# A change to a kernel

A Trainium2 kernel in raw Bass. Each change is traced through the code before it is run; then its result is given, and at the end why.

## The inputs

From the reference program:

~~~python
D_MODEL = 1024
BATCH = 1
SEQ = 512
DEPTH = 2
GRID_W = 64
CTX_LEN = 256
NORM_EPS = 1e-6
NA_HEADS = 8
NA_HEAD_DIM = 64
NA_WIDTH = NA_HEADS * NA_HEAD_DIM
NA_MAX_ROWS = 8
NA_COLS = 16
HY_WIDTH = D_MODEL - NA_WIDTH
HY_ORDER = 2
HY_SHORT = 3
HY_EMB = 33
HY_BANDS = (HY_EMB - 1) // 2
HY_FFN = 64
HY_MIN_DECAY = math.log(1e-2) / 1.5
HY_MAX_DECAY = math.log(1e-2) / 0.3
EVEN_IN = 3 * NA_WIDTH + (HY_ORDER + 1) * HY_WIDTH
RW_HEAD = 64
RW_HEADS = D_MODEL // RW_HEAD
RW_DECAY_LORA = 64
RW_AAA_LORA = 64
RW_GATE_LORA = 160
RW_GN_EPS = 64e-5
FFN_HIDDEN = -(-8 * D_MODEL // (3 * 256)) * 256
N_EVEN = (DEPTH + 1) // 2
N_ODD = DEPTH // 2
kernel_name = 'hybrid_natten_hyena_rwkv7_dit'
~~~

The reference program's inputs, by name, type and shape:

~~~text
x: float32 [1, 512, 1024]
c: float32 [1, 1024]
ctx: float32 [1, 256, 1024]
c_ctx: float32 [1024]
mod_w: float32 [2, 1024, 6144]
mod_b: float32 [2, 6144]
norm_g: float32 [2, 4, 1024]
ffn_w1: float32 [2, 1024, 2816]
ffn_w3: float32 [2, 1024, 2816]
ffn_w2: float32 [2, 2816, 1024]
mix_w_in: float32 [1, 1024, 3072]
mix_w_out: float32 [1, 1024, 1024]
na_rpb: float32 [1, 8, 15, 31]
hy_short_w: float32 [1, 3, 1536]
hy_short_b: float32 [1, 1536]
hy_pos_w1: float32 [1, 33, 64]
hy_pos_b1: float32 [1, 64]
hy_pos_w2: float32 [1, 64, 64]
hy_pos_b2: float32 [1, 64]
hy_pos_w3: float32 [1, 64, 2048]
hy_sin_freq: float32 [1, 64]
hy_skip: float32 [1, 2, 512]
rw_mu: float32 [1, 6, 1024]
rw_w_rkv: float32 [1, 3, 1024, 1024]
rw_w_o: float32 [1, 1024, 1024]
rw_w0: float32 [1, 2, 1024]
rw_w1: float32 [1, 2, 1024, 64]
rw_w2: float32 [1, 2, 64, 1024]
rw_a0: float32 [1, 2, 1024]
rw_a1: float32 [1, 2, 1024, 64]
rw_a2: float32 [1, 2, 64, 1024]
rw_g1: float32 [1, 1024, 160]
rw_g2: float32 [1, 160, 1024]
rw_k_k: float32 [1, 1024]
rw_k_a: float32 [1, 1024]
rw_r_k: float32 [1, 2, 16, 64]
rw_ln_w: float32 [1, 1024]
rw_ln_b: float32 [1, 1024]
~~~

## The kernel

This version passes the check below. Parts that the changes do not touch are left out, as marked.

~~~python
import concourse.bass as bass
from concourse import mybir
from contextlib import ExitStack
import numpy as np
import math
F32 = mybir.dt.float32
F32R = mybir.dt.float32r
ALU = mybir.AluOpType
ACT = mybir.ActivationFunctionType
AX_X = mybir.AxisListType.X
D = 1024
L = 512
C = 256
T = L + C
CT = D // 128
F = 2816
FT = F // 128
HALF = T // 2
GRID = 64
ROWS = L // GRID
# ... lines 21 to 27 left out
CH = 64
DLORA = 64
GLORA = 160
EPS = 1e-6
GN_EPS = 64e-5
PI = math.pi
SLOTS = 4
SLOT_K = 11
# ... lines 36 to 47 left out
        back = m.reshape(2, n // 2, 2, n // 256, 128).transpose(4, 0, 2, 3, 1) / n
# ... lines 49 to 55 left out
        halves = np.concatenate([np.arange(0, n, 2), np.arange(1, n, 2)])
# ... lines 57 to 60 left out
    lo, hi = math.log(1e-2) / 1.5, math.log(1e-2) / 0.3
# ... lines 62 to 77 left out
def hybrid_dit_kernel(nc, a, out):
    ctx = ExitStack()
    with ctx:
        def sb(name, shape, dt=F32):
            return ctx.enter_context(nc.sbuf_tensor(name, shape, dt))
        def sem(name):
            return ctx.enter_context(nc.semaphore(name))
        PS = ctx.enter_context(nc.psum_tensor("PS", [128, 8, 512], F32))
        NROWS = (80, 96, 104, 80)
        PBASE = (0, 80, 176, 280)
        with ExitStack() as places:
            XR, HR, YR, PR, WRR, TMPR = (places.enter_context(nc.sbuf_tensor(name, shape, F32R)) for name, shape in (
# ... lines 90 to 95 left out
        X = sb("X", [128, CT, T])
        Hraw = sb("Hraw", [128, CT * HP])
        H = Hraw[:, 0:CT * T].rearrange("p (c t) -> p c t", c=CT)
        Hpad = Hraw[:, :].rearrange("p (c t) -> p c t", c=CT)
        Y = sb("Y", [128, CT, T])
        Yf = Y[:, :, :].rearrange("p c t -> p (c t)")
        P = sb("P", [128, 24, T])
        Pf = P[:, :, :].rearrange("p c t -> p (c t)")
        WR = sb("WR", [128, SLOTS, SLOT_K, 128])
        WRf = WR[:, :, :, :].rearrange("p s k m -> p (s k m)")
        TMPN = 9624
        TMP = sb("TMP", [128, TMPN])
        ident = sb("ident", [128, 128])
        ones = sb("ones", [128, 128])
        PC = sb("PC", [128, sum(NROWS)])
        modT = sb("modT", [128, 2, 48, 2])
        DER = sb("DER", [128, 2, 4, 2, 8])
        small = sb("small", [128, 64])
        CS = sb("CS", [128, CT, 32])
        EXTRA = sb("extra", [128, 2304])
        hyc = sb("hyc", [128, 1264])
# ... lines 117 to 123 left out
        def col(k):
            return PC[:, k:k + 1]
# ... lines 126 to 128 left out
        SW_COL, SB_COL, SKIP_COL, MU_COL = (PBASE[2] + x for x in (0, 36, 48, 56))
        W0_COL, A0_COL, KK_COL, KA_COL, RK_COL, LNW_COL, LNB_COL = (PBASE[3] + x for x in (0, 16, 32, 40, 48, 64, 72))
        def halves(bank, n=T):
            if n == T:
                return PS[:, bank:bank + 2, 0:HALF]
            return PS[:, bank, 0:n]
        def as_halves(ap, n=T):
            return ap.rearrange("p (h t) -> p h t", h=2) if n == T else ap
        def segs(n=T):
            return ((0, L, 0), (L, T, 1)) if n == T else ((0, L, 0),)
# ... lines 139 to 150 left out
        w_full = [sem(f"w_full{s}") for s in range(SLOTS)]
        slots_used = sem("slots_used")
        sq_ready = sem("sq_ready")
        sq_used = sem("sq_used")
        root_ready = sem("root_ready")
        rstd_ready = sem("rstd_ready")
        scaled = sem("scaled")
        normed = sem("normed")
# ... lines 159 to 164 left out
        SQ, ROOT, SCL, GATE, _ = carve(TMP, [2 * T, T, 2 * T, 2 * T, 0])
        SQ = SQ.rearrange("p (s t) -> p s t", s=2)
        SCL = SCL.rearrange("p (s t) -> p s t", s=2)
        GATE = GATE.rearrange("p (s t) -> p s t", s=2)
# ... lines 169 to 178 left out
        def dense_load(sp, d, first=False):
# ... lines 180 to 197 left out
        H_R = HR[:, 0:CT * T].rearrange("p (c t) -> p c t", c=CT)
        WH = TMPR[:, 7 * T:7 * T + SLOTS * 1024].rearrange("p (s k m) -> p s k m", s=SLOTS, m=128)
        weights_hi = sem("weights_hi")
        weights_split = sem("weights_split")
        input_hi = sem("input_hi")
        input_split = sem("input_split")
        def split_weights_pool(pool, d, before):
            with pool.Fori(0, d.groups) as i:
                for s in range(SLOTS):
                    pool.wait_ge(w_full[s], 16 * (i + d.base + 1))
                    pool.sem_inc(passed, 1)
                    raw, hi, lo = WR[:, s, 0:CT, :], WH[:, s], WRR[:, s, 0:CT, :]
                    nc.gpsimd.tensor_copy(hi, raw).then_inc(weights_hi, 1)
                    pool.wait_ge(weights_hi, before + 4 * i + s + 1)
                    nc.gpsimd.tensor_tensor(lo, raw, hi.bitcast(F32), ALU.subtract).then_inc(weights_split, 1)
        def split_slots_pool(pool, base, slots, before):
            for t in range(slots):
                s = t % SLOTS
                pool.wait_ge(w_full[s], 16 * (base + t // SLOTS + 1))
                raw, hi, lo = WR[:, s, 0:CT, :], WH[:, s], WRR[:, s, 0:CT, :]
# ... lines 218 to 238 stand in the diff
                    u = s if d.kind == "plain" else s // 2
                    bank = 2 * s if d.kind != "long" else 4 * u
                    begins = d.kind != "long" or s % 2 == 0
                    ends = d.kind != "long" or s % 2 == 1
                    if d.kind == "plain" or s % 2 == 0:
                        pe.wait_ge(d.unit_free, d.units * i + u + 1)
                    pe.wait_ge(w_full[s], 16 * (i + d.base + 1))
                    k0, kn = (SLOT_K * (s % 2), SLOT_K) if d.kind == "long" else (0, CT)
                    for k in range(kn):
                        if ready and s == 0:
                            pe.wait_ge(ready[0], ready[1] + k + 1)
                        for h0, h1, b in (((0, HALF, 0), (HALF, T, 1)) if d.n == T else ((0, L, 0),)):
                            last = nc.tensor.matmul(
                                PS[:, bank + b, 0:h1 - h0], WR[:, s, k, :], d.rhs(k0 + k)[:, h0:h1],
                                start=begins and k == 0, stop=ends and k == kn - 1)
                    last.then_inc(slots_used, 1)
        def dense_evict_act(act, d):
            if d.kind != "gate":
                act.sem_inc(d.unit_free, d.units)
            with act.Fori(0, d.groups) as i:
                for u in range(d.units):
                    last_slot = u if d.kind == "plain" else (2 * u if d.kind == "gate" else 2 * u + 1)
                    bank = 2 * u if d.kind == "plain" else 4 * u
                    act.wait_ge(slots_used, 4 * d.base + 4 * i + last_slot + 1)
                    if d.kind == "gate":
                        nc.scalar.activation(as_halves(GATE[:, u, 0:d.n], d.n), halves(bank, d.n), ACT.Silu)\
                          .then_inc(silu_ready, 1)
                    else:
                        act.wait_ge(consts_in, CONST_DMAS)
                        dst = d.dest[:, bass.ds(d.units * i + u, 1), 0:d.n].rearrange("p a t -> p (a t)")
                        nc.scalar.activation(as_halves(dst, d.n), halves(bank, d.n), ACT.Copy)\
                          .then_inc(d.unit_free, 1)
        def gate_evict_dve(v, d, silu_base):
            v.sem_inc(d.unit_free, d.units)
            with v.Fori(0, d.groups) as i:
                for u in range(2):
                    v.wait_ge(slots_used, 4 * d.base + 4 * i + 2 * u + 2)
                    v.wait_ge(silu_ready, silu_base + 2 * i + u + 1)
                    dst = d.dest[:, bass.ds(2 * i + u, 1), 0:d.n].rearrange("p a t -> p (a t)")
                    nc.vector.tensor_tensor(as_halves(dst, d.n), as_halves(GATE[:, u, 0:d.n], d.n),
# ... lines 279 to 318 stand in the diff
                if residual is not None:
                    v.wait_ge(scaled, q * CT + t + 1)
                    l, k = residual
                    for s0, s1, w in segs(n):
                        last = nc.vector.scalar_tensor_tensor(
                            X[:, t, s0:s1], SCL[:, t % 2, s0:s1], DER[:, l, k, w, t:t + 1], X[:, t, s0:s1],
                            ALU.mult, ALU.add)
# ... lines 326 to 331 stand in the diff
                act.wait_ge(normed, NORMED_BASE[q] + t + 1)
                nc.scalar.activation(hi(t), raw(t), ACT.Copy).then_inc(input_hi, 1)
            for t in range(CT):
                if split and t:
                    upper(t - 1)
                act.wait_ge(scaled, q * CT + t + 1)
                for s0, s1, w in segs(n):
                    j = (0 if k == 0 else 24) + t
                    last = nc.scalar.activation(dest(t, s0, s1), SCL[:, t % 2, s0:s1], ACT.Identity,
                                                bias=modT[:, l, j, w:w + 1], scale=DER[:, l, k, w, t:t + 1])
                last.then_inc(normed, 1)
            if split:
                upper(CT - 1)
        NORMED_BASE = {0: 0, 2: 8, 4: 16, 6: 24}
        hid_hi = sem("hid_hi")
        hid_split = sem("hid_split")
        down_mm = sem("down_mm")
        down_evicted = sem("down_evicted")
# ... lines 350 to 364 left out
        def down_pe(pe, d, before):
            for t in range(FT):
                part, first = t // d.part_slots, t % d.part_slots * d.per_slot
                hi, lo = (x[:, t % SLOTS].rearrange("p k m -> p (k m)") for x in (WH, WRR[:, :, 0:CT, :]))
# ... lines 369 to 386 left out
            pe.sem_inc(slots_used, 2)
        def down_act(act, d):
            def out(m):
                part, at = m // d.tiles, m % d.tiles
                if at < d.tiles - 1:
                    act.wait_ge(down_mm, d.mm_before + part * (d.tiles - 1) + at + 1)
                else:
                    act.wait_ge(slots_used, 4 * d.base + d.part_slots * (part + 1))
                nc.scalar.activation(as_halves(d.dest[:, m, 0:d.n], d.n), halves(2 * at if d.n == T else at, d.n), ACT.Copy)                  .then_inc(down_evicted, 1)
            for q in range(d.parts * FT):
                if q < 4:
                    act.wait_ge(slots_used, 4 * d.base)
                else:
                    act.wait_ge(slots_used, 4 * d.base + (q - 4) // d.per_slot + 1)
                if q < FT:
                    act.wait_ge(d.gate.unit_free, d.gate.units + q + 1)
# ... lines 403 to 408 stand in the diff
        def down_dve(v, d):
            for q in range(d.parts * FT):
# ... lines 411 to 416 stand in the diff
            def start(self, i):
                assert i is None or self.k in (0, self.per), (self.k, self.per)
                self.turn, self.k = i * self.per, 0
            def link(self, ins):
                self.k += 1
                ins.then_inc(self.s, 1)
# ... lines 423 to 428 left out
        SC, PT, ST = carve(WRf, [4 * L, 4 * L, 32])
        SC = SC.rearrange("p (s t) -> p s t", s=4)
        PT = PT.rearrange("p (s k q) -> p s k q", s=4, k=4)
        ST = ST.rearrange("p (s x) -> p s x", s=4)
        VT, _ = carve(Yf, [2 * 10 * 128, 0])
        VT = VT.rearrange("p (b k c) -> p b k c", b=2, k=10)
# ... lines 435 to 474 left out
        def attn_pe(pe):
# ... lines 476 to 491 left out
            def values(i, b):
# ... lines 493 to 495 left out
                for k in VBATCH[b]:
                    src = v[:, L + 128 * (k - 8):L + 128 * (k - 8) + 128] if k >= 8 else \
# ... lines 498 to 970 left out
        def products(eng, ledger, waiter, r, f, cols):
            x, k, m = WAVE[r % 2][:, f, :, :, cols], KER[r % 2][:, f, :, :, cols], MIX[r % 2][:, f, :, cols]
            u = f"{r}.{f}"
            def at(name):
                waiter.wait_ge(ledger.sem, ledger[name + u])
            waiter.wait_ge(HDV.sem, HDV["zb" + u])
            waiter.wait_ge(HDV.sem, HDV["kb" + u])
            ledger.done(eng.tensor_tensor(m, k[:, 1], x[:, 1], ALU.mult), "bs" + u)
            at("bs")
            ledger.done(eng.tensor_tensor(k[:, 1], k[:, 1], x[:, 0], ALU.mult), "bc" + u)
            ledger.done(eng.tensor_tensor(x[:, 1], k[:, 0], x[:, 1], ALU.mult), "as" + u)
            at("bc")
            ledger.done(eng.tensor_tensor(x[:, 0], k[:, 0], x[:, 0], ALU.mult), "ac" + u)
            at("as")
            ledger.done(eng.tensor_tensor(x[:, 1], x[:, 1], k[:, 1], ALU.add), "yi" + u)
            at("ac")
            ledger.done(eng.tensor_tensor(x[:, 0], x[:, 0], m, ALU.subtract), "yr" + u)
            at("yr")
            ledger.done(eng.tensor_tensor(m[:, 0], x[:, 1, 0], x[:, 1, 1], ALU.add), "ei" + u)
            ledger.done(eng.tensor_tensor(m[:, 1], x[:, 1, 0], x[:, 1, 1], ALU.subtract), "oi" + u)
            at("oi")
            ledger.done(eng.tensor_tensor(x[:, 1, 0], x[:, 0, 0], x[:, 0, 1], ALU.add), "er" + u)
            ledger.done(eng.tensor_tensor(x[:, 1, 1], x[:, 0, 0], x[:, 0, 1], ALU.subtract), "or" + u)
# ... lines 994 to 1131 left out
        MOD_SUM, MOD_TURN = 6, 7
# ... lines 1133 to 1184 left out
        def mod_cols_dve(v, g):
# ... lines 1186 to 1190 left out
            src = PS[:, MOD_TURN, :].rearrange("p (q j r) -> p q j r", q=4, j=4)[:, :, :, 0:2]
            nc.vector.tensor_tensor(dst, src, b, ALU.add).then_inc(mod_added, 1)
            v.wait_ge(mod_added, g + 1)
            for w in range(2):
                for k in ((0,), (1,), (2, 3))[part]:
                    m = modT[:, l, 8 * (1, 2, 4, 5)[k]:8 * (1, 2, 4, 5)[k] + 8, w]
                    gain = PC[:, G_COL(l, k, 0):G_COL(l, k, 0) + 8]
                    last = nc.vector.scalar_tensor_tensor(DER[:, l, k, w, :], m, 1.0 if k % 2 == 0 else 0.0, gain,
                                                          ALU.add, ALU.mult)
# ... lines 1200 to 1206 stand in the diff
        IN_TILES = 24
        IN_UNITS = 3
# ... lines 1209 to 1218 stand in the diff
                        sp.wait_ge(normed, CT)
# ... lines 1220 to 1239 stand in the diff
                        mod_turn_pe(pe, LATE[n][0] - 1)
            mod_turn_pe(pe, NMOD - 1)
        def inproj_act(act):
            for t in range(IN_TILES):
                act.wait_ge(slots_used, t + 1)
                act.wait_ge(consts_in, CONST_DMAS)
                b = 2 * (t % IN_UNITS)
                if t < 12:
                    groups, scale = (4, CH ** -0.5) if t < 4 else (8, 1.0)
                    for r0, r1, bank in ((0, 6, 0), (6, ROWS, 1)):
                        dst = P[:, t, 0:L].rearrange("p (x r c) -> p r x c", x=groups, r=ROWS)[:, r0:r1]
                        src = PS[:, b + bank, 0:GRID * (r1 - r0)].rearrange("p (r x c) -> p r x c", r=r1 - r0, x=groups)
                        nc.scalar.activation(dst, src, ACT.Copy, scale=scale)
                    nc.scalar.activation(P[:, t, L:T], PS[:, b + 1, 128:HALF], ACT.Copy, scale=scale)\
                      .then_inc(inproj.unit_free, 1)
# ... lines 1255 to 1259 left out
        consts_set = sem("consts_set")
# ... lines 1261 to 1282 left out
        inproj = Dense("inproj", "plain", 6, 0, a["mix_w_in"], lambda k: H_R[:, k, :], P,
                       lo=lambda k: YR[:, k, :])
        outproj = Dense("outproj", "plain", 2, 6, a["mix_w_out"], lambda k: H[:, k, :], Y)
        gate0 = Dense("gate0", "gate", 11, 8, (a["ffn_w1"][0], a["ffn_w3"][0]), lambda k: H_R[:, k, :], P,
                      lo=lambda k: YR[:, k, :])
        down0 = Down(19, a["down0"], gate0, 2, Y, HR, (0, 0, 0))
        def padded(t, s0, s1, shift=0):
            at = s0 + (1 if s0 < L else 2) + shift
            return Hpad[:, t, at:at + s1 - s0]
        XX = Y
        TH, AH, GH, GH2, RAW = carve(TMP, [T, T, L, L, 2 * T])
        RAW = RAW.rearrange("p (s t) -> p s t", s=2)
        MIXES = (5, 1, 4, 3, 2, 0)
        LORA = 25
        GR = GLORA - 128
        pads_set = sem("pads_set")
        back_in = sem("back_in")
        xx_ready = sem("xx_ready")
        mix_ready = sem("mix_ready")
        lora_hid = sem("lora_hid")
        gate_hid = sem("gate_hid")
        class Projection:
            def __init__(self, n, hi, lo, at):
                self.n, self.hi, self.lo, self.at = n, hi, lo, at
        WIDE = (P[:, 0:8, :], P[:, 8:16, :])
        value = Projection(T, PR[:, 16:24, :], XR, 0)
        value.base = LORA + 1
        key = Projection(T, PR[:, 0:8, :], PR[:, 8:16, :], CT)
        recept = Projection(L, PR[:, 16:24, :], XR, 2 * CT)
        PROJECTIONS = [(w, d, m) for w, d in enumerate((value, key, recept)) for m in range(CT)]
        KEEP = EXTRA[:, 0:3 * T].rearrange("p (s t) -> p s t", s=3)
        mix_raw = sem("mix_raw")
        kept_tile = sem("kept_tile")
# ... lines 1316 to 1333 stand in the diff
            def upper(d, k):
                act.wait_ge(mix_raw, d.at + k + 1)
                if d is key and k == 0:
                    act.wait_ge(slots_used, 4 * (LORA + 1))
# ... lines 1338 to 1344 stand in the diff
                    upper((key, recept)[w], m)
                act.wait_ge(slots_used, 4 * value.base + t + 1)
                if t >= 3:
                    act.wait_ge(kept_out[t % 3], 16 * (t // 3))
                nc.scalar.activation(as_halves(KEEP[:, t % 3, 0:d.n], d.n), halves(2 * (t % SLOTS), d.n), ACT.Copy)\
                  .then_inc(kept_tile, 1)
        def mixes_sp(sp):
            g1 = a["rw_g1"][0].rearrange("(k p) r -> p k r", p=128)
            parts = [(0, WR[:, 0, 0:CT, :], g1[:, :, 0:128], w_full[0]),
                     (1, WR[:, 1, 0:CT, 0:GR], g1[:, :, 128:GLORA], w_full[1])]
# ... lines 1355 to 1358 left out
            for s, dst, src, signal in parts:
                sp.wait_ge(slots_used, 4 * (LORA - 1) + s + 1)
                sp.dma_start(dst, src).then_inc(signal, 16)
        def mixes_pe(pe):
            jobs = ((0, WIDE[0], 128, L), (1, WIDE[0], GR, L), (2, WIDE[1], 128, T), (3, WIDE[0], 128, T))
            for s, x, m, n in jobs:
                pe.wait_ge(w_full[s], 16 * (LORA + 1))
                if s >= 2:
                    pe.wait_ge(back_in, 32)
                for k in range(CT):
                    pe.wait_ge(mix_ready, 8 * max(s - 1, 0) + k + 1)
                    for h0, h1, b in (((0, HALF, 0), (HALF, T, 1)) if n == T else ((0, L, 0),)):
                        last = nc.tensor.matmul(PS[0:m, 2 * s + b, 0:h1 - h0], WR[:, s, k, 0:m], x[:, k, h0:h1],
                                                start=k == 0, stop=k == CT - 1)
                last.then_inc(slots_used, 1)
        def mixes_act(act):
            u = 4 * LORA
            act.wait_ge(slots_used, u + 1)
# ... lines 1377 to 1399 stand in the diff
                    v.wait_ge(slots_used, 4 * LORA + 2)
                    v.wait_ge(lora_hid, 2)
                    nc.vector.tensor_scalar(GH, GH, 0.5, 0.5, ALU.mult, ALU.add).then_inc(gate_hid, 1)
                    nc.vector.tensor_scalar(GH2[0:GR, :], GH2[0:GR, :], 0.5, 0.5, ALU.mult, ALU.add)\
                      .then_inc(gate_hid, 1)
                if d is value:
                    v.wait_ge(x_kept, 16)
                elif d is key:
# ... lines 1408 to 1414 stand in the diff
                    for s0, s1, _ in segs(L if mu in (0, 5) else T):
# ... lines 1416 to 1425 stand in the diff
        NX = NCH
        BK = 16
        NBLK = NX * 2 * (TC // BK)
# ... lines 1429 to 2114 left out
        inproj.done = IN_TILES
        ZH, ZL = PR[:, 0:CT, 0:L], PR[:, CT:2 * CT, 0:L]
        SPLIT_MIXOUT, SPLIT_GATE1 = 2 * CT + 3 * CT, 2 * CT + 4 * CT
        mixout = Dense("mixout", "plain", 2, 32, a["rw_w_o"], lambda k: ZH[:, k, :], H, L, lo=lambda k: ZL[:, k, :])
        gate1 = Dense("gate1", "gate", 11, 34, (a["ffn_w1"][1], a["ffn_w3"][1]), lambda k: YR[:, k, 0:L], P, L,
                      lo=lambda k: H_R[:, k, 0:L])
        down1 = Down(45, a["down1"], gate1, 1, H, YR[:, :, :].rearrange("p c t -> p (c t)"), (2 * FT, 2 * (CT // 2 - 1), CT), L)
        Yt = lambda t: Y[:, t, :]
        Xt = lambda t: X[:, t, :]
        Xl = lambda t: X[:, t, 0:L]
        Hl = lambda t: H[:, t, 0:L]
# ... lines 2126 to 2129 left out
        def _(sp):
# ... lines 2131 to 2145 left out
        def _(pe):
            norm_pe(pe, 0, T, lambda e: e.wait_ge(consts_in, CONST_DMAS))
            mod_early_pe(pe)
            inproj_pe(pe)
            attn_pe(pe)
            hyena_pe(pe)
# ... lines 2152 to 2200 stand in the diff
            projections_act(act)
            scan_act(act)
# ... lines 2203 to 2216 stand in the diff
            split_weights_pool(pool, inproj, 0)
            attn_pool(pool)
            hyena_pool(pool)
            split_weights_pool(pool, gate0, SPLITS["gate0"])
            split_slots_pool(pool, down0.base, FT, SPLITS["down0"])
            pool.wait_ge(slots_used, 4 * down0.base + FT)
            for at in (0, L + 1, T + 2):
                nc.gpsimd.memset(Hpad[:, :, at:at + 1], 0.0).then_inc(pads_set, 1)
            split_slots_pool(pool, value.base, 24, SPLITS["value"])
# ... lines 2226 to 2230 left out
        def _(v):
            chain = Chain(v, dve_step)
            inputs_dve(v)
            norm_scale_dve(v, 0, lambda t: X[:, t, :], T, split=SPLIT[0], between=lambda: mod_cols_dve(v, 0))
            for g in range(1, NMOD):
                mod_cols_dve(v, g)
            attn_dve(v)
            hyena_dve(v, chain)
            norm_scale_dve(v, 1, lambda t: Y[:, t, :], T, residual=(0, 1), gains=2)
# ... lines 2240 to 2247 stand in the diff
                v.wait_ge(input_hi, SPLIT_MIXOUT + k + 1)
                nc.vector.tensor_tensor(ZL[:, k, :], Z[:, k, :], ZH[:, k, :].bitcast(F32), ALU.subtract)\
                  .then_inc(input_split, 1)
            v.wait_ge(x_back, 16)
            norm_scale_dve(v, 5, Hl, L, residual=(1, 1), gains=5)
# ... lines 2253 to 2258 stand in the diff
        "hy_sin_freq", "hy_skip", "rw_mu", "rw_w_rkv", "rw_w_o", "rw_w0", "rw_w1", "rw_w2", "rw_a0", "rw_a1",
        "rw_a2", "rw_g1", "rw_g2", "rw_k_k", "rw_k_a", "rw_r_k", "rw_ln_w", "rw_ln_b"]
PARAMS = ("c", "c_ctx", "norm_g", "mod_b", "hy_short_w", "hy_short_b", "hy_skip", "rw_mu", "rw_w0", "rw_a0", "rw_k_k",
          "rw_k_a", "rw_r_k", "rw_ln_w", "rw_ln_b")
def neighbourhood_bias(rpb):
    row, col = np.arange(ROWS), np.arange(GRID).reshape(4, 16)
    key = np.array([0, 8, 24, 32])[:, None] + np.arange(32)
    first = np.clip(col - WIN // 2, 0, GRID - WIN)[:, :, None]
    inside = (key[:, None] >= first) & (key[:, None] < first + WIN)
    at = np.where(inside, key[:, None] - col[:, :, None] + WIN - 1, 2 * WIN - 1)
    down = row[None, :] - row[:, None] + ROWS - 1
    padded = np.pad(rpb, ((0, 0), (0, 0), (0, 1)), constant_values=-1e30)
    table = padded[:, down[None, :, None, None, :, None], at.reshape(4, 1, 16, 4, 1, 8)]
    return table.reshape(NH // 2, 2, 4, 128, 256).transpose(0, 3, 1, 2, 4).reshape(NH // 2, 128, 2048)
def layouts(x):
    tiles = lambda w: w.reshape(*w.shape[:-2], w.shape[-2] // 128, 128, w.shape[-1] // 128, 128)
# ... lines 2275 to 2304 left out
~~~

## The check

Each version is built for the chip and then run in the instruction-level simulator with its race detector on. The run must end, and the outputs must be finite and agree with the reference within bounds. A version can fail by a data race, a semaphore race, a deadlock, NaN or inf, wrong values, a read of memory that it has not written, or a refusal by the build. The simulator fills memory that was never written with NaN and refuses most reads of bytes that still belong to an earlier tile.

## Change 1, to the kernel above

~~~diff
--- before.py
+++ after.py
@@ -218,21 +218,73 @@
                 nc.gpsimd.tensor_copy(hi, raw).then_inc(weights_hi, 1)
                 pool.wait_ge(weights_hi, before + t + 1)
                 nc.gpsimd.tensor_tensor(lo, raw, hi.bitcast(F32), ALU.subtract).then_inc(weights_split, 1)
+        def split_products(d, s, k, bank):
+            w_hi, w_lo = WH[:, s, k, :], WRR[:, s, k, :]
+            for p, (w, x) in enumerate(((w_hi, d.rhs(k)), (w_hi, d.lo(k)), (w_lo, d.rhs(k)))):
+                for h0, h1, b in (((0, HALF, 0), (HALF, T, 1)) if d.n == T else ((0, L, 0),)):
+                    last = nc.tensor.matmul(PS[:, bank + b, 0:h1 - h0], w, x[:, h0:h1],
+                                            start=k + p == 0, stop=k == CT - 1 and p == 2)
+            return last
+        def split_first_pe(pe, d, before, tiles_before, slots=SLOTS):
+            for k in range(CT):
+                pe.wait_ge(input_split, tiles_before + k + 1)
+                for s in range(slots):
+                    if k == 0:
+                        pe.wait_ge(weights_split, before + s + 1)
+                    last = split_products(d, s, k, 2 * s)
+                    if k == CT - 1:
+                        last.then_inc(slots_used, 1)
         def split_dense_pe(pe, d, before, tiles_before):
-            with pe.Fori(0, d.groups) as i:
+            split_first_pe(pe, d, before, tiles_before)
+            with pe.Fori(1, d.groups) as i:
                 for s in range(SLOTS):
                     if d.kind == "plain" or s % 2 == 0:
                         pe.wait_ge(d.unit_free, d.units * i + (s if d.kind == "plain" else s // 2) + 1)
                     pe.wait_ge(weights_split, before + 4 * i + s + 1)
                     for k in range(CT):
-                        if s == 0:
-                            pe.wait_ge(input_split, tiles_before + k + 1)
-                        w_hi, w_lo = WH[:, s, k, :], WRR[:, s, k, :]
-                        for p, (w, x) in enumerate(((w_hi, d.rhs(k)), (w_hi, d.lo(k)), (w_lo, d.rhs(k)))):
-                            for h0, h1, b in (((0, HALF, 0), (HALF, T, 1)) if d.n == T else ((0, L, 0),)):
-                                last = nc.tensor.matmul(PS[:, 2 * s + b, 0:h1 - h0], w, x[:, h0:h1],
-                                                        start=k + p == 0, stop=k == CT - 1 and p == 2)
+                        last = split_products(d, s, k, 2 * s)
                     last.then_inc(slots_used, 1)
+        def mixout_pe(pe):
+            split_first_pe(pe, mixout, SPLITS["mixout"], SPLIT_MIXOUT)
+            for s in range(SLOTS):
+                pe.wait_ge(mixout.unit_free, mixout.units + s + 1)
+                pe.wait_ge(weights_split, SPLITS["mixout"] + SLOTS + s + 1)
+                for k in range(CT):
+                    last = split_products(mixout, s, k, 2 * s)
+                last.then_inc(slots_used, 1)
+                norm_pe(pe, 5, L, lambda e: None, ((0, 1), (2, 3), (4,), (5,))[s])
+            norm_pe(pe, 5, L, lambda e: None, (6, 7))
+        def mixout_act(act):
+            act.sem_inc(mixout.unit_free, mixout.units)
+            for t in range(CT):
+                act.wait_ge(slots_used, 4 * mixout.base + t + 1)
+                nc.scalar.activation(mixout.dest[:, t, 0:L], PS[:, 2 * (t % SLOTS), 0:L], ACT.Copy)\
+                  .then_inc(mixout.unit_free, 1)
+                norm_squares_act(act, 5, Hl, L, lambda e, t: e.wait_ge(mixout.unit_free, mixout.units + t + 1), (t,))
+        def outproj_pe(pe):
+            for t in range(CT):
+                s = t % SLOTS
+                pe.wait_ge(outproj.unit_free, t + 1)
+                pe.wait_ge(w_full[s], 16 * (t // SLOTS + outproj.base + 1))
+                for k in range(CT):
+                    for h in range(2):
+                        last = nc.tensor.matmul(PS[:, 2 * s + h, 0:HALF], WR[:, s, k, :],
+                                                outproj.rhs(k)[:, HALF * h:HALF * h + HALF], start=k == 0, stop=k == CT - 1)
+                last.then_inc(slots_used, 1)
+                if t == CT - 2:
+                    norm_pe(pe, 1, T, lambda e: e.wait_ge(outproj.unit_free, outproj.units + SLOTS + 1), range(0, 5))
+            norm_pe(pe, 1, T, lambda e: None, range(5, CT))
+        def outproj_act(act):
+            act.sem_inc(outproj.unit_free, outproj.units)
+            done = lambda e, t: e.wait_ge(outproj.unit_free, outproj.units + t + 1)
+            for t in range(CT):
+                act.wait_ge(slots_used, 4 * outproj.base + t + 1)
+                nc.scalar.activation(as_halves(outproj.dest[:, t, :]), halves(2 * (t % SLOTS)), ACT.Copy)\
+                  .then_inc(outproj.unit_free, 1)
+                if t == SLOTS:
+                    norm_squares_act(act, 1, lambda t: Y[:, t, :], T, done, range(0, 5))
+                elif t > SLOTS:
+                    norm_squares_act(act, 1, lambda t: Y[:, t, :], T, done, (t,))
         def dense_pe(pe, d, ready=None):
             with pe.Fori(0, d.groups) as i:
                 for s in range(SLOTS):
@@ -279,40 +331,75 @@
                                             halves(4 * u + 2, d.n), ALU.mult).then_inc(d.unit_free, 1)
         silu_ready = sem("silu_ready")
         SPLITS = {"gate0": 24, "down0": 68, "value": 90, "mixout": 114, "gate1": 122, "down1": 166}
-        def norm_squares_act(act, q, src, n, ready):
-            for t in range(CT):
+        inverse_ready = sem("inverse_ready")
+        spread = sem("spread")
+        ROOTS, INVERSE_ROOT = hyc[:, 240:432], hyc[:, 448:640]
+        SQ_BASE = [0, 8, 16, 24, 29, 37, 45, 53, 61]
+        SUM_BANK = [0, 0, 0, 0, 0, 1, 0, 0]
+        WIDE_SQ = [TMP[:, T * x:T * x + T] for x in (0, 1, 3, 4, 5, 6)]
+        def square_of(q, t):
+            return WIDE_SQ[t % 6] if q in (1, 3, 5, 7) else SQ[:, t % 2, :]
+        def norm_squares_act(act, q, src, n, ready, tiles=range(CT)):
+            for t in tiles:
                 ready(act, t)
-                if t >= 2 or q > 0:
-                    act.wait_ge(sq_used, q * CT + t - 1)
-                nc.scalar.activation(SQ[:, t % 2, 0:n], src(t), ACT.Square).then_inc(sq_ready, 1)
-            act.wait_ge(sq_used, q * CT + CT)
-            nc.scalar.activation(as_halves(ROOT[:, 0:n], n), halves(0, n), ACT.Sqrt, bias=small[:, 0:1])\
-              .then_inc(root_ready, 1)
-        def norm_pe(pe, q, n, before):
+                back = 6 if q in (1, 5) else 2
+                if t >= back or q > 0 and back == 2:
+                    act.wait_ge(sq_used, SQ_BASE[q] + t - back + 1)
+                nc.scalar.activation(square_of(q, t)[:, 0:n], src(t), ACT.Square).then_inc(sq_ready, 1)
+        def quarters(n):
+            return PS[:, 2:6, 0:n // 4]
+        def as_quarters(ap):
+            return ap.rearrange("p (j t) -> p j t", j=4)
+        def norm_root_act(act, q, n):
+            act.wait_ge(sq_used, SQ_BASE[q + 1])
+            nc.scalar.activation(ROOTS[:, 0:n // 4], PS[:, SUM_BANK[q], 0:n // 4], ACT.Sqrt, scale=1.0 / (D * D),
+                                 bias=small[:, 0:1]).then_inc(root_ready, 1)
+            if q % 2 == 0:
+                act.wait_ge(spread, q // 2 + 1)
+                nc.scalar.activation(as_quarters(ROOT[:, 0:n]), quarters(n), ACT.Copy).then_inc(rstd_ready, 1)
+        def norm_squares_dve(v, q, n, tiles, src, at):
+            for t, slot in zip(tiles, at):
+                v.wait_ge(down_evicted, (0 if q == 3 else CT) + t + 1)
+                nc.vector.tensor_tensor(WIDE_SQ[slot][:, 0:n], src(t), src(t), ALU.mult).then_inc(sq_ready, 1)
+        def norm_sum(pe, q, n, i, squares):
+            pe.wait_ge(sq_ready, SQ_BASE[q] + i + 1)
+            count = SQ_BASE[q + 1] - SQ_BASE[q]
+            w = n // 4
+            for j in range(4):
+                last = nc.tensor.matmul(PS[32 * j:32 * j + 32, SUM_BANK[q], 0:w], ones[:, 0:32],
+                                        squares[:, w * j:w * j + w], start=i == 0, stop=i == count - 1)
+            last.then_inc(sq_used, 1)
+            if i == count - 1:
+                pe.wait_ge(inverse_ready, q + 1)
+                for j in range(4):
+                    last = nc.tensor.matmul(PS[:, 2 + j, 0:w], ones[32 * j:32 * j + 1, :],
+                                            INVERSE_ROOT[32 * j:32 * j + 1, 0:w], start=True, stop=True)
+                last.then_inc(rstd_ready if q % 2 else spread, 1)
+        def norm_pe(pe, q, n, before, tiles=range(CT)):
             before(pe)
-            for t in range(CT):
-                pe.wait_ge(sq_ready, q * CT + t + 1)
-                for h0, h1, b in (((0, HALF, 0), (HALF, T, 1)) if n == T else ((0, L, 0),)):
-                    last = nc.tensor.matmul(PS[:, b, 0:h1 - h0], ones[:, :], SQ[:, t % 2, h0:h1],
-                                            start=t == 0, stop=t == CT - 1)
-                last.then_inc(sq_used, 1)
-        def norm_scale_dve(v, q, src, n, residual=None, split=None, gains=0, between=None):
+            for t in tiles:
+                norm_sum(pe, q, n, t, square_of(q, t))
+        def norm_scale_dve(v, q, src, n, residual=None, split=None, gains=0, between=None,
+                           each=None):
             def lower(t):
                 hi, raw, lo, before = split
                 v.wait_ge(input_hi, before + t + 1)
                 nc.vector.tensor_tensor(lo(t), raw(t), hi(t).bitcast(F32), ALU.subtract).then_inc(input_split, 1)
             v.wait_ge(root_ready, q + 1)
-            nc.vector.reciprocal(halves(2, n), as_halves(ROOT[:, 0:n], n)).then_inc(rstd_ready, 1)
-            v.wait_ge(rstd_ready, q + 1)
+            nc.vector.reciprocal(INVERSE_ROOT[:, 0:n // 4], ROOTS[:, 0:n // 4]).then_inc(inverse_ready, 1)
             if between:
                 between()
+            v.wait_ge(rstd_ready, q + 1)
+            rstd = ROOT[:, 0:n] if residual is None else quarters(n)
+            flat = (lambda ap: ap) if residual is None else (lambda ap: as_quarters(ap))
             if gains:
                 v.wait_ge(gains_ready, gains)
             for t in range(CT):
                 if residual is None and t >= 2:
                     v.wait_ge(normed, NORMED_BASE[q] + t - 1)
-                ins = nc.vector.tensor_tensor(as_halves(SCL[:, t % 2, 0:n], n), as_halves(src(t), n),
-                                              halves(2, n), ALU.mult)
+                if each and t:
+                    each(t - 1)
+                ins = nc.vector.tensor_tensor(flat(SCL[:, t % 2, 0:n]), flat(src(t)), rstd, ALU.mult)
                 ins.then_inc(scaled, 1)
                 if split and t:
                     lower(t - 1)
@@ -326,6 +413,8 @@
                     last.then_inc(x_updated, 1)
             if split:
                 lower(CT - 1)
+            if each:
+                each(CT - 1)
         def norm_shift_act(act, q, n, l, k, dest, split=None):
             def upper(t):
                 hi, raw, _, before = split
@@ -403,6 +492,9 @@
                 if q == FT + 2:
                     for m in range(d.tiles):
                         out(m)
+                if FT + 6 <= q < FT + 10:
+                    act.wait_ge(down_evicted, q - FT - 5)
+                    nc.scalar.activation(WIDE_SQ[q - FT - 6], d.dest[:, q - FT - 6, :], ACT.Square).then_inc(first_squares, 1)
                 nc.scalar.activation(d.hi[:, q % 4, :], P[:, q % FT, 0:d.n], ACT.Copy).then_inc(hid_hi, 1)
             for m in range(CT - d.tiles, CT):
                 out(m)
@@ -411,6 +503,15 @@
                 v.wait_ge(hid_hi, d.split_before + q + 1)
                 nc.vector.tensor_tensor(d.lo[:, q % 4, :], P[:, q % FT, 0:d.n], d.hi[:, q % 4, :].bitcast(F32),
                                         ALU.subtract).then_inc(hid_split, 1)
+                if FT + 11 <= q < FT + 14:
+                    m = q - FT - 10
+                    v.wait_ge(first_squares, m + 1)
+                    if m > 1:
+                        v.wait_ge(first_added, m - 1)
+                    nc.vector.tensor_tensor(WIDE_SQ[0], WIDE_SQ[0], WIDE_SQ[m], ALU.add)\
+                      .then_inc(sq_ready if m == 3 else first_added, 1)
+        first_squares = sem("first_squares")
+        first_added = sem("first_added")
         class Chain:
             def __init__(self, eng, s, per=0):
                 self.eng, self.s, self.per, self.k, self.turn = eng, s, per, 0, 0
@@ -1200,7 +1301,7 @@
             last.then_inc(gains_ready, 1)
         def inputs_dve(v):
             nc.vector.memset(CS[:, :, :], 0.0).then_inc(c_silu, 1)
-            nc.vector.memset(small[:, 0:1], EPS).then_inc(consts_set, 1)
+            nc.vector.memset(small[:, 0:1], EPS / (D * D)).then_inc(consts_set, 1)
             nc.vector.memset(small[:, 1:2], -1.0).then_inc(consts_set, 1)
             nc.vector.memset(small[:, 3:4], GN_EPS).then_inc(consts_set, 1)
             v.wait_ge(params_in, 16)
@@ -1209,10 +1310,12 @@
         def late_chunks(t):
             return range(len(LATE) * t // IN_TILES, len(LATE) * (t + 1) // IN_TILES)
         def inproj_sp(sp):
+            for t in range(SLOTS):
+                sp.dma_start(WR[:, t, 0:CT, :], inproj.w[t]).then_inc(w_full[t], 16)
             for t in range(IN_TILES):
                 if t >= SLOTS:
                     sp.wait_ge(slots_used, t - SLOTS + 1)
-                sp.dma_start(WR[:, t % SLOTS, 0:CT, :], inproj.w[t]).then_inc(w_full[t % SLOTS], 16)
+                    sp.dma_start(WR[:, t % SLOTS, 0:CT, :], inproj.w[t]).then_inc(w_full[t % SLOTS], 16)
                 for n in late_chunks(t):
                     if n == 0:
                         sp.wait_ge(scaled, CT)
@@ -1220,20 +1323,19 @@
                         sp.wait_ge(mod_cols, 1)
                     mod_late_sp(sp, n)
         def inproj_pe(pe):
+            split_first_pe(pe, inproj, 0, 0, IN_UNITS)
             for t in range(IN_TILES):
                 u = t % IN_UNITS
                 if t >= IN_UNITS:
                     pe.wait_ge(inproj.unit_free, t - IN_UNITS + 1)
-                pe.wait_ge(weights_split, t + 1)
-                for k in range(CT):
-                    if t == 0:
-                        pe.wait_ge(input_split, k + 1)
-                    w_hi, w_lo = WH[:, t % SLOTS, k, :], WRR[:, t % SLOTS, k, :]
-                    for p, (w, x) in enumerate(((w_hi, inproj.rhs(k)), (w_hi, inproj.lo(k)), (w_lo, inproj.rhs(k)))):
-                        for b in range(2):
-                            last = nc.tensor.matmul(PS[:, 2 * u + b, 0:HALF], w, x[:, HALF * b:HALF * b + HALF],
-                                                    start=k + p == 0, stop=k == CT - 1 and p == 2)
-                last.then_inc(slots_used, 1)
+                    pe.wait_ge(weights_split, t + 1)
+                    for k in range(CT):
+                        w_hi, w_lo = WH[:, t % SLOTS, k, :], WRR[:, t % SLOTS, k, :]
+                        for p, (w, x) in enumerate(((w_hi, inproj.rhs(k)), (w_hi, inproj.lo(k)), (w_lo, inproj.rhs(k)))):
+                            for b in range(2):
+                                last = nc.tensor.matmul(PS[:, 2 * u + b, 0:HALF], w, x[:, HALF * b:HALF * b + HALF],
+                                                        start=k + p == 0, stop=k == CT - 1 and p == 2)
+                    last.then_inc(slots_used, 1)
                 for n in late_chunks(t):
                     mod_late_pe(pe, n)
                     if n % CT == 2 and n > CT:
@@ -1316,18 +1418,31 @@
         kept_out = [sem(f"kept_out{s}") for s in range(3)]
         SPLIT_MIX = 2 * CT
         def projections_pe(pe):
+            def products(t, d, k):
+                w_hi, w_lo = WH[:, t % SLOTS, k, :], WRR[:, t % SLOTS, k, :]
+                for p, (wt, x) in enumerate(((w_hi, d.hi), (w_hi, d.lo), (w_lo, d.hi))):
+                    for h0, h1, b in (((0, HALF, 0), (HALF, T, 1)) if d.n == T else ((0, L, 0),)):
+                        last = nc.tensor.matmul(PS[:, 2 * (t % SLOTS) + b, 0:h1 - h0], wt, x[:, k, h0:h1],
+                                                start=k + p == 0, stop=k == CT - 1 and p == 2)
+                return last
+            for k in range(CT):
+                pe.wait_ge(input_split, SPLIT_MIX + k + 1)
+                for t in range(SLOTS):
+                    if k == 0:
+                        pe.wait_ge(lora_hid, t + 1)
+                        pe.wait_ge(weights_split, SPLITS["value"] + t + 1)
+                    last = products(t, value, k)
+                    if k == CT - 1:
+                        last.then_inc(slots_used, 1)
             for t, (w, d, m) in enumerate(PROJECTIONS):
-                if t >= SLOTS:
-                    pe.wait_ge(kept_tile, t - SLOTS + 1)
+                if t < SLOTS:
+                    continue
+                pe.wait_ge(kept_tile, t - SLOTS + 1)
                 pe.wait_ge(weights_split, SPLITS["value"] + t + 1)
                 for k in range(CT):
                     if m == 0:
                         pe.wait_ge(input_split, SPLIT_MIX + d.at + k + 1)
-                    w_hi, w_lo = WH[:, t % SLOTS, k, :], WRR[:, t % SLOTS, k, :]
-                    for p, (wt, x) in enumerate(((w_hi, d.hi), (w_hi, d.lo), (w_lo, d.hi))):
-                        for h0, h1, b in (((0, HALF, 0), (HALF, T, 1)) if d.n == T else ((0, L, 0),)):
-                            last = nc.tensor.matmul(PS[:, 2 * (t % SLOTS) + b, 0:h1 - h0], wt, x[:, k, h0:h1],
-                                                    start=k + p == 0, stop=k == CT - 1 and p == 2)
+                    last = products(t, d, k)
                 last.then_inc(slots_used, 1)
             pe.wait_ge(kept_tile, len(PROJECTIONS))
         def projections_act(act):
@@ -1338,7 +1453,14 @@
                 if d is recept and k == 0:
                     act.wait_ge(slots_used, 4 * value.base + CT)
                 nc.scalar.activation(d.hi[:, k, 0:d.n], RAW[:, (d.at + k) % 2, 0:d.n], ACT.Copy).then_inc(input_hi, 1)
+            u = 4 * LORA
             for k in range(CT):
+                if k == 2:
+                    act.wait_ge(slots_used, u + 3)
+                    nc.scalar.activation(as_halves(TH), halves(4), ACT.Tanh).then_inc(lora_hid, 1)
+                if k == 6:
+                    act.wait_ge(slots_used, u + 4)
+                    nc.scalar.activation(as_halves(AH), halves(6), ACT.Copy).then_inc(lora_hid, 1)
                 upper(value, k)
             for t, (w, d, m) in enumerate(PROJECTIONS):
                 if w < 2:
@@ -1377,23 +1499,22 @@
             nc.scalar.activation(GH, PS[:, 0, 0:L], ACT.Tanh, scale=0.5).then_inc(lora_hid, 1)
             act.wait_ge(slots_used, u + 2)
             nc.scalar.activation(GH2[0:GR, :], PS[0:GR, 2, 0:L], ACT.Tanh, scale=0.5).then_inc(lora_hid, 1)
-            act.wait_ge(slots_used, u + 3)
-            nc.scalar.activation(as_halves(TH), halves(4), ACT.Tanh).then_inc(lora_hid, 1)
-            act.wait_ge(slots_used, u + 4)
-            nc.scalar.activation(as_halves(AH), halves(6), ACT.Copy).then_inc(lora_hid, 1)
+        def neighbours_dve(v, t):
+            if t == 0:
+                v.wait_ge(pads_set, 3)
+            v.wait_ge(normed, NORMED_BASE[4] + t + 1)
+            for s0, s1, _ in segs():
+                ins = nc.vector.tensor_tensor(XX[:, t, s0:s1], padded(t, s0, s1, -1), padded(t, s0, s1, 1), ALU.add)
+            ins.then_inc(xx_ready, 1)
+            v.wait_ge(xx_ready, 2 * t + 1)
+            for s0, s1, _ in segs():
+                ins = nc.vector.scalar_tensor_tensor(XX[:, t, s0:s1], XX[:, t, s0:s1], 0.5, padded(t, s0, s1),
+                                                     ALU.mult, ALU.subtract)
+            ins.then_inc(xx_ready, 1)
+            v.wait_ge(xx_ready, 2 * t + 2)
+            nc.vector.scalar_tensor_tensor(WIDE[0][:, t, 0:L], XX[:, t, 0:L], col(MU_COL + 8 * MIXES[0] + t),
+                                           padded(t, 0, L), ALU.mult, ALU.add).then_inc(mix_ready, 1)
         def mixes_dve(v):
-            v.wait_ge(pads_set, 3)
-            for t in range(CT):
-                v.wait_ge(normed, NORMED_BASE[4] + t + 1)
-                for s0, s1, _ in segs():
-                    ins = nc.vector.tensor_tensor(XX[:, t, s0:s1], padded(t, s0, s1, -1), padded(t, s0, s1, 1), ALU.add)
-                ins.then_inc(xx_ready, 1)
-                v.wait_ge(xx_ready, 2 * t + 1)
-                for s0, s1, _ in segs():
-                    ins = nc.vector.scalar_tensor_tensor(XX[:, t, s0:s1], XX[:, t, s0:s1], 0.5, padded(t, s0, s1),
-                                                         ALU.mult, ALU.subtract)
-                ins.then_inc(xx_ready, 1)
-            v.wait_ge(xx_ready, 2 * CT)
             for n, mu in enumerate(MIXES):
                 d = (None, None, None, value, key, recept)[n]
                 if n == 2:
@@ -1408,7 +1529,13 @@
                     v.wait_ge(slots_used, 4 * (LORA + 1))
                 elif d is recept:
                     v.wait_ge(slots_used, 4 * value.base + CT)
+                def lower(t):
+                    v.wait_ge(input_hi, SPLIT_MIX + d.at + t + 1)
+                    nc.vector.tensor_tensor(d.lo[:, t, 0:d.n], RAW[:, t % 2, 0:d.n], d.hi[:, t, 0:d.n].bitcast(F32),
+                                            ALU.subtract).then_inc(input_split, 1)
                 for t in range(CT):
+                    if n == 0:
+                        continue
                     if d and d.at + t >= 2:
                         v.wait_ge(input_split, SPLIT_MIX + d.at + t - 1)
                     dst = RAW[:, t % 2] if d else WIDE[n % 2][:, t]
@@ -1416,10 +1543,10 @@
                         ins = nc.vector.scalar_tensor_tensor(dst[:, s0:s1], XX[:, t, s0:s1], col(MU_COL + 8 * mu + t),
                                                              padded(t, s0, s1), ALU.mult, ALU.add)
                     ins.then_inc(mix_raw if d else mix_ready, 1)
-                    if d:
-                        v.wait_ge(input_hi, SPLIT_MIX + d.at + t + 1)
-                        nc.vector.tensor_tensor(d.lo[:, t, 0:d.n], dst[:, 0:d.n], d.hi[:, t, 0:d.n].bitcast(F32),
-                                                ALU.subtract).then_inc(input_split, 1)
+                    if d and t:
+                        lower(t - 1)
+                if d:
+                    lower(CT - 1)
         TC = 64
         NCH = T // TC
         NLAT = L // TC
@@ -2152,49 +2279,53 @@
             for c in range(4):
                 pe.wait_ge(HDV.sem, HDV[f"z2.{c}"])
                 pe.wait_ge(HDV.sem, HDV[f"z3.{c}"])
-            dense_pe(pe, outproj)
-            norm_pe(pe, 1, T, lambda e: None)
+            outproj_pe(pe)
             norm_pe(pe, 2, T, lambda e: None)
             split_dense_pe(pe, gate0, SPLITS["gate0"], CT)
             pe.wait_ge(gate0.unit_free, gate0.done)
             down_pe(pe, down0, SPLITS["down0"])
-            norm_pe(pe, 3, T, lambda e: None)
+            pe.wait_ge(down_evicted, 5)
+            for i, slot in enumerate((0, 4, 5, 1, 2)):
+                norm_sum(pe, 3, T, i, WIDE_SQ[slot])
             norm_pe(pe, 4, T, lambda e: None)
             mixes_pe(pe)
-            pe.wait_ge(lora_hid, 4)
             projections_pe(pe)
             pe.wait_ge(scan_in, 16 * 5)
             pe.wait_ge(gate_hid, 2)
             scan_pe(pe)
             pe.wait_ge(dve_done, DV["z", CT - 1])
-            split_dense_pe(pe, mixout, SPLITS["mixout"], SPLIT_MIXOUT)
-            norm_pe(pe, 5, L, lambda e: None)
+            mixout_pe(pe)
             norm_pe(pe, 6, L, lambda e: None)
             split_dense_pe(pe, gate1, SPLITS["gate1"], SPLIT_GATE1)
             pe.wait_ge(gate1.unit_free, gate1.done)
             down_pe(pe, down1, SPLITS["down1"])
-            norm_pe(pe, 7, L, lambda e: None)
+            pe.wait_ge(down_evicted, CT + 1)
+            for i in range(CT):
+                norm_sum(pe, 7, L, i, WIDE_SQ[i % 6])
             output_pe(pe, 32)
         @block.scalar
         def _(act):
             inputs_act(act)
             act.wait_ge(consts_set, 3)
             norm_squares_act(act, 0, lambda t: X[:, t, :], T, lambda e, t: e.wait_ge(x_in[t // 4], 16))
+            norm_root_act(act, 0, T)
             mod_row_act(act, 0)
             act.wait_ge(gains_ready, 1)
             norm_shift_act(act, 0, T, 0, 0, lambda t, s0, s1: Y[:, t, s0:s1], SPLIT[0])
             inproj_act(act)
             attn_act(act)
             hyena_act(act)
-            dense_evict_act(act, outproj)
-            norm_squares_act(act, 1, lambda t: Y[:, t, :], T, lambda e, t: e.wait_ge(outproj.unit_free, outproj.done))
+            outproj_act(act)
+            norm_root_act(act, 1, T)
             norm_squares_act(act, 2, lambda t: X[:, t, :], T, lambda e, t: e.wait_ge(x_updated, t + 1))
+            norm_root_act(act, 2, T)
             act.wait_ge(gains_ready, 3)
             norm_shift_act(act, 2, T, 0, 2, lambda t, s0, s1: Y[:, t, s0:s1], SPLIT[2])
             dense_evict_act(act, gate0)
             down_act(act, down0)
-            norm_squares_act(act, 3, lambda t: Y[:, t, :], T, lambda e, t: e.wait_ge(down_evicted, t + 1))
+            norm_root_act(act, 3, T)
             norm_squares_act(act, 4, Xt, T, lambda e, t: e.wait_ge(x_updated, 8 + t + 1))
+            norm_root_act(act, 4, T)
             act.wait_ge(gains_ready, 4)
             norm_shift_act(act, 4, T, 1, 0, padded)
             mixes_act(act)
@@ -2203,14 +2334,15 @@
             for k in range(CT):
                 act.wait_ge(dve_done, DV["z", CT - 1])
                 nc.scalar.activation(ZH[:, k, :], Z[:, k, :], ACT.Copy).then_inc(input_hi, 1)
-            dense_evict_act(act, mixout)
-            norm_squares_act(act, 5, Hl, L, lambda e, t: e.wait_ge(mixout.unit_free, mixout.done))
+            mixout_act(act)
+            norm_root_act(act, 5, L)
             norm_squares_act(act, 6, Xl, L, lambda e, t: e.wait_ge(x_updated, 16 + t + 1))
+            norm_root_act(act, 6, L)
             act.wait_ge(gains_ready, 6)
             norm_shift_act(act, 6, L, 1, 2, lambda t, s0, s1: H[:, t, s0:s1], SPLIT[6])
             dense_evict_act(act, gate1)
             down_act(act, down1)
-            norm_squares_act(act, 7, Hl, L, lambda e, t: e.wait_ge(down_evicted, CT + t + 1))
+            norm_root_act(act, 7, L)
             output_act(act)
         @block.gpsimd
         def _(pool):
@@ -2240,8 +2372,9 @@
             norm_scale_dve(v, 2, lambda t: X[:, t, :], T, split=SPLIT[2])
             gate_evict_dve(v, gate0, 0)
             down_dve(v, down0)
+            norm_squares_dve(v, 3, T, range(4, 8), Yt, (4, 5, 1, 2))
             norm_scale_dve(v, 3, Yt, T, residual=(0, 3), gains=3)
-            norm_scale_dve(v, 4, Xt, T)
+            norm_scale_dve(v, 4, Xt, T, each=lambda t: neighbours_dve(v, t))
             mixes_dve(v)
             scan_dve(v)
             for k in range(CT):
@@ -2253,6 +2386,9 @@
             norm_scale_dve(v, 6, Xl, L, split=SPLIT[6])
             gate_evict_dve(v, gate1, 22)
             down_dve(v, down1)
+            norm_squares_dve(v, 7, L, range(0, 6), Hl, range(0, 6))
+            v.wait_ge(sq_used, SQ_BASE[7] + 2)
+            norm_squares_dve(v, 7, L, range(6, 8), Hl, (0, 1))
             norm_scale_dve(v, 7, Hl, L, residual=(1, 3), gains=6)
 _INS = ["x", "c", "ctx", "c_ctx", "mod_w", "mod_b", "norm_g", "ffn_w1", "ffn_w3", "ffn_w2", "mix_w_in", "mix_w_out",
         "na_rpb", "hy_short_w", "hy_short_b", "hy_pos_w1", "hy_pos_b1", "hy_pos_w2", "hy_pos_b2", "hy_pos_w3",
~~~

### Trace

1. The hunks, in order.
- `split_products`, `split_first_pe`, `split_dense_pe`: the first group now runs k-outer over banks 2s and 2s+1. Its `unit_free` wait is gone.
- `mixout_pe/act`, `outproj_pe/act`: projection interleaved with norms 5 and 1. Semaphores `slots_used`, `unit_free`, `sq_ready`, `sq_used`.
- Norm helpers: sums in four quadrants of bank 0 (bank 1 for q=5), root in `hyc[:, 240:432]`, inverse in `hyc[:, 448:640]`, broadcast to banks 2..5. New `inverse_ready`, `spread`, `SQ_BASE`, `WIDE_SQ`; `each` callback.
- `down_act`, `down_dve`: early squares, folded through `first_squares` and `first_added`.
- `inputs_dve`: epsilon divided by D².
- `inproj_sp`, `inproj_pe`: four loads first, three tiles k-outer.
- `projections_*`, `mixes_*`: the TH and AH evictions move, `neighbours_dve` is fused into norm 4, and `lower` lags by one tile.
- Engine blocks: matching calls.

2. Norm arithmetic. Each sum matmul has K=128, M=32 and writes `PS[32 * j:32 * j + 32, SUM_BANK[q], 0:w]`, with w=192 for T and 128 for L. Do four `start` flags in one bank clear each other? The Trainium skill's PSUM page makes the zero region bank × written quadrant, and each j owns one quadrant, so no. The old code fed the `ones` product to Sqrt with bias EPS and no scale, so that product is the mean, which puts `ones` at 1/D. The new root is sqrt(mean + EPS)/D, its inverse is D·rstd, and the K=1 product with `ones` gives rstd. Row 32j of `INVERSE_ROOT` holds segment j, sent to bank 2+j. Starts 0/32/64/96 are legal tile rows, and the four row tiles go to four different banks. Another reader of `small[:, 0:1]` or of those `hyc` columns would be in lines left out.

3. Norm 0. PE: sums, wait `inverse_ready` 1, broadcast, `spread` 1, then `mod_early_pe`. ACT: root, wait `spread` 1, copy into ROOT, `rstd_ready` 1, `mod_row_act`. DVE: reciprocal, `mod_cols_dve(v, 0)`, then wait `rstd_ready` 1. Does moving `between()` make a cycle? The inverse is signalled before it, and PE and ACT reach the modulation work without DVE's later steps. No cycle. Odd q: PE increments `rstd_ready` directly, so q+1 holds for every q.

4. Input projection. Banks 0..5 lose no protection: the first `input_split` follows `scaled`, which follows the ACT copy out of banks 2..5 and its root read of bank 0. PE needs weights 0..2 at k=0, and the first four DMAs now precede the `scaled` wait of late chunk 0. At t=3, u=0, PE waits `unit_free` 1, which ACT gives after tile 0. The three first increments plus 21 make 24. Whether WR slots 1..3 were in use earlier stands in left-out lines.

5. Outproj. `unit_free` starts at 4. Tile 4 waits 5, and tile 7 waits 8. After tile 6 PE waits 4+4+1=9, so tile 4 has left banks 0 and 1, and the sum enters bank 0 while tiles 5..7 sit in banks 2..7. ACT squares 0..4 into `WIDE_SQ` 0..4 without a slot wait. Tile 6 waits `sq_used` 8+6-6+1=9, tile 7 waits 10. PE supplies both before tile 7's square is needed. The broadcast into banks 2..5 needs the inverse, hence tile 7's square, hence every eviction. Closed. `WIDE_SQ` 2 and 3 overlap SCL, which DVE rewrites only after `rstd_ready`, behind all sums.

6. Norm 2 and gate0. SQ slot 0 waits `sq_used` 15, exactly norm 1's tile 6 in slot 0; slot 1 waits 16. DVE reads broadcast 1 from banks 2..5 while PE sums in bank 0: different banks. Broadcast 2 waits for DVE's next reciprocal, behind norm 1's loop. Gate0's first group starts on `input_split`, after ROOT has been copied. Fori starts at i=1 and needs `unit_free` 3, one real eviction. Last trip i=10: 2·10+1+1=22, produced by earlier evictions.

7. Down0 and norm 3. At q=28..31 ACT waits `down_evicted` 1..4, already issued at q=24, and squares tiles 0..3. DVE at q=33..35 adds slots 1, 2, 3 into slot 0; m=2 waits `first_added` 1, m=3 waits 2, and m=3 signals `sq_ready` 25. Tiles 4..7 go to slots 4, 5, 1, 2. Is slot 1 or 2 still being read? Adds 1 and 2 were waited for; slot 3, read by the last add, is avoided. Slots 4 and 5 are GATE, finished with. PE sums slots (0, 4, 5, 1, 2), the same order, five items, 24 to 29. `down_evicted` 5 frees bank 0, since tile 4 was its last occupant. Norm 4 starts with waits 28 and 29: slot 1's sum is the 28th, so both slots are free.

8. Norm 4 with neighbours. At t, DVE has issued `scaled` for t-1, then waits `normed` 16+t, which ACT meets from that scaling alone. `pads_set` comes from Pool after down0, independent of DVE. XX is Y, whose norm 3 reads are over. GH spans TMP 1536..2047 and ROOT starts at 1536: can ACT's Tanh overwrite rstd during scaling? ACT waits for the first LoRA job, whose k=7 needs `mix_ready` 8, issued after the last scale. Closed. `mix_ready` still receives 8 for n=0, and `continue` avoids a second set.

9. Value projection. PE at k=0 waits `lora_hid` up to 4, which ACT issues at its k=6. ACT before that needs `mix_raw` 1..6 from DVE. Does DVE need PE's projections there? Value needs only `x_kept`, `input_hi` and its own `input_split`; n=2 needs LoRA jobs and `lora_hid` 2, both earlier. No cycle. RAW: the write at index i waits for lower i-2. At key t=0 the wait is 16+7, covering index 6, the previous user of slot 0. `lower(CT - 1)` completes the count before the next projection. TH and AH are at TMP 0..1535, outside RAW at 2560..4095.

10. Mixout. Its L-wide outputs use banks 0, 2, 4, 6; the sum uses bank 1, untouched. The removed unit wait is covered by `input_split`, behind ACT's ZH copies and its earlier scan work. ACT tile 6 waits `sq_used` 38, supplied after PE's tile 4. PE consumes squares (0,1), (2,3), 4, 5, then 6, 7, each produced from an already finished tile. Norm 6 waits 44 and 45, matching slots 0 and 1.

11. Down1 and norm 7. The early-square branches need q≥28 and never run for 22 trips. `down_evicted` 9 frees bank 0 while ACT drains banks 1..7. DVE squares 0..5, waits `sq_used` 55, then reuses slots 0 and 1; PE indexes `i % 6`. The total is 61 = `SQ_BASE[8]`.

12. Weighing. No fault appears in the printed lines. The riskiest new access is the wide squares sharing TMP with SCL, GATE and SQ, above all DVE reusing slots 1 and 2 in norm 3. It closes by `v.wait_ge(first_added, m - 1)` together with the slot order (4, 5, 1, 2). What remains is the lifetime of the `hyc` columns during norm 0 and of the WR slots at the start, both in left-out lines. The forecast is a pass.

Verdict before the run: it passes the check (chance of passing: 80 in 100).

### Result

The version passed the check. It also gave the right result on a Trainium2 chip.

## Why change 1 passed

A near version failed with a data race:

~~~text
PsumBankConflict: PSUM bank conflict (core 0): PE WRITE(PS) and the earlier Activation READ(PS) both use PSUM bank 0, partitions 0-31, and nothing orders them: the earlier instruction is Activation instruction #425 and engine PE is only synchronized with Activation instructions through #424.
Prior Instruction I-16715 : ACT Activation wait:S[down_mm]>=4 out=[dt.float32@Y_set+3072:[[6144, 128], [1, 768]]] in=[dt.float32@PS_set:[[4096, 128], [512, 2], [1, 384]], 0, 1, 0] func=ActivationFunctionType.Copy  update:S[down_evicted]++1
[cut]
~~~

From that version to this one:

~~~diff
--- before.py
+++ after.py
@@ -2285,4 +2285,5 @@
             pe.wait_ge(gate0.unit_free, gate0.done)
             down_pe(pe, down0, SPLITS["down0"])
+            pe.wait_ge(down_evicted, 5)
             for i, slot in enumerate((0, 4, 5, 1, 2)):
                 norm_sum(pe, 3, T, i, WIDE_SQ[slot])
@@ -2299,7 +2300,6 @@
             pe.wait_ge(gate1.unit_free, gate1.done)
             down_pe(pe, down1, SPLITS["down1"])
+            pe.wait_ge(down_evicted, CT + 1)
             for i in range(CT):
-                if i == 0:
-                    pe.wait_ge(down_evicted, CT + 1)
                 norm_sum(pe, 7, L, i, WIDE_SQ[i % 6])
             output_pe(pe, 32)
~~~

The easiest place to break is the first sum of norm 3. Down0's second part holds tile 4 in banks 0 and 1, and ACT evicts it only after its `hid_hi` loop, in `for m in range(CT - d.tiles, CT)`. The first square no longer comes after that eviction. ACT squares tiles 0 to 3 at q=28..31, and DVE folds them and raises `sq_ready` to 25 at q=35. That count therefore says nothing about tile 4, and `norm_sum` writes bank 0. The line `pe.wait_ge(down_evicted, 5)` orders it, since the fifth eviction is tile 4's.

The near version lacked that wait. Its message names the pair: a PE write and the ACT read to `Y_set+3072` (4·768, tile 4) under `down_mm` >= 4, in bank 0. PE knew of Activation only through #424; the eviction is #425. In the kernel before the change, ACT made norm 3's squares after every `out(m)`, so `sq_ready` covered bank 0.

The later sums need no further wait. Tiles 5 to 7 sit in banks 2 to 7, and the broadcast into banks 2..5 needs all squares, hence `down_evicted` 8. The rule is the PSUM page's: two engines must not touch one bank and quadrant at once, so guard by bank. The message applies it.

The trace in hindsight. The forecast was right. Step 7 decided it: "`down_evicted` 5 frees bank 0, since tile 4 was its last occupant" is the very order the near version lacked. Recounted: `sq_ready` 25 to 29, `first_squares` 1 to 4, waits 28 and 29 in norm 4, 9 in outproj, 38 in mixout, 55 in norm 7. 

The value 1/D for `ones` in step 2 was inferred from the old Sqrt, as its setting is left out; the correct outputs support it. The pass also settles, for the simulator, the doubts about the `hyc` columns and the early WR loads, which rested on left-out lines. The chip result was right too, though one right result does not by itself prove every ordering.

To carry over. When the first part of a reduction is produced earlier, or moved to another engine, check whether its ready semaphore still implies that the sum's PSUM bank has been evicted. If not, the TensorE write needs a wait that covers the eviction of that bank's last occupant, or the sum goes to a different bank, as norm 5's does in bank 1.
